# A change to a kernel

A Trainium2 kernel in raw Bass. Each change is traced through the code before it is run; then its result is given, and at the end why.

## The inputs

From the reference program:

~~~python
D_MODEL = 1024
BATCH = 1
SEQ = 512
DEPTH = 2
CHUNK = 128
RET_HEADS = 4
RET_QK_DIM = 128
RET_V_DIM = 256
RET_QK_WIDTH = RET_HEADS * RET_QK_DIM
RET_V_WIDTH = RET_HEADS * RET_V_DIM
GMLP_GROUPS = 4
GMLP_WIDTH = D_MODEL
GMLP_GROUP_DIM = GMLP_WIDTH // GMLP_GROUPS
POOL_WINDOWS = (2, 4, 8, 16)
POOL_GROUPS = 4
POOL_WIDTH = D_MODEL
POOL_GROUP_DIM = POOL_WIDTH // POOL_GROUPS
N_BRANCH = 3
BRANCH_WIDTH = D_MODEL
D_FF = 4 * D_MODEL
N_MOD = 6
ROPE_BASE = 10000.0
EPS = 1e-6
SPLITS = (RET_QK_WIDTH, RET_QK_WIDTH, RET_V_WIDTH, RET_V_WIDTH,
          GMLP_WIDTH, GMLP_WIDTH, POOL_WIDTH, N_BRANCH * D_MODEL)
D_IN = 2 * RET_QK_WIDTH + 2 * RET_V_WIDTH + 2 * GMLP_WIDTH + POOL_WIDTH + N_BRANCH * D_MODEL
N_A_LAYERS = DEPTH // 2
N_B_LAYERS = DEPTH - N_A_LAYERS
A_HEADS = 16
A_HEAD_DIM = D_MODEL // A_HEADS
A_QKV_WIDTH = 3 * A_HEADS * A_HEAD_DIM
Q_BLOCK = 128
B_GROUPS = ((128, 1), (512, 4), (2048, 16))
B_N_GROUPS = len(B_GROUPS)
B_HEADS_PER_GROUP = 8
def setup_inputs(seed=0):
    out = dict(first_inputs(seed))
    for name, value in second_inputs(seed + 1).items():
        if name != "x":
            out[name + "_2"] = value
    return out
def setup_inputs(seed=0):
    import zlib
    import numpy as np
    out = dict(_drawn_inputs(seed))
    spreads = {}
    factors = {'norm1': 4.821,
     'norm2': 3.449,
     'bs_gmlp': 2.72,
     'vnorm_gmlp': 8.0,
     'b_pool': 29.19,
     'kv_norm_g_2': 3.232,
     'ffn_conv_b_2': 2.869}
    for name, (base, spread) in spreads.items():
        noise = np.random.default_rng([zlib.crc32(name.encode()), seed]).standard_normal(out[name].shape)
        drawn = base * np.exp(spread * noise) if base else spread * noise
        out[name] = __import__('jax').numpy.asarray(drawn.astype(out[name].dtype))
    for name, factor in factors.items():
        out[name] = (out[name] * factor).astype(out[name].dtype)
    return out
~~~

## The kernel

This version passes the check below. Parts that the changes do not touch are left out, as marked.

~~~python
from contextlib import ExitStack, contextmanager
import numpy as np
import concourse.bass as bass
from concourse import mybir
F32 = mybir.dt.float32
F32R = mybir.dt.float32r
I32 = mybir.dt.int32
ACT = mybir.ActivationFunctionType
ALU = mybir.AluOpType
AX = mybir.AxisListType
P = 128
S = 512
D = 1024
KT = D // P
TT = S // P
LAYERS = 2
R_HEADS, R_V = 4, 256
A_HEADS = 16
FF2 = 2816
SLABS = (8, 8, 6)
EPS = 1e-6
NEG = -1e30
RING = 4
ADA_TICKS = ((0, 1), (2, 3, 4), (5, 6), (7,))
# ... lines 25 to 30 stand in the diff
FIRST_MOD = (8, 0, None, 9, 10, 2, 11, 3, 12, 4, 13, 5, 14, 6, 15, 7)
FIRST_SHIFT = tuple(n for n, m in enumerate(FIRST_MOD) if m is None)
SHIFT_BANK = (3,)
POOL_RESTS = 7
LAYER_TILES = N_ADA + 8 * 8 + 3 * 16 + 4 + 8 * 7
LAYER_BANKS = LAYER_TILES - N_ADA + 4
FFN2_TILES = 2 * sum(SLABS) + 8 * len(SLABS)
# ... lines 38 to 48 left out
W_KV, W_MIX, W_FFN, W_FIN, W_FIN1, W_CW, W_CB, W_BF, W_ALL = 0, 8, 24, 40, 48, 56, 56 + 264, 56 + 352, 56 + 368
UP = 2 * FF2 // P
class Count:
    def __init__(self, start=0):
        self.n, self.off = start, None
    def value(self, back=0):
        return self.n - back if self.off is None else self.off + (self.n - back)
    def next(self, k=1):
        self.n += k
        return self.value()
# ... lines 59 to 73 left out
def build(nc, stream, first, xT, crow, pos, consts, decay, tables, ws, bs, vec2, wf, outT):
    with ExitStack() as ctx:
        def sb(name, shape, dt=F32):
            return ctx.enter_context(nc.sbuf_tensor(name, shape, dt))
        def sem(name):
            return ctx.enter_context(nc.semaphore(name))
        raw = sb("raw", [P, RING, TILE])
        hi = sb("hi", [P, RING, TILE], F32R)
        lo = sb("lo", [P, RING, TILE], F32R)
        x = sb("x", [P, KT, S])
        with nc.sbuf_tensor("hH", [P, KT, S], F32R) as hH, nc.sbuf_tensor("hL", [P, KT, S], F32R) as hL:
            pass
        hF = sb("hF", [P, 2 * KT * S])
        with nc.sbuf_tensor("yH", [P, KT, S], F32R) as yH, nc.sbuf_tensor("yL", [P, KT, S], F32R) as yL:
            pass
        yF = sb("yF", [P, 2 * KT * S])
        with nc.sbuf_tensor("halved", [P, 3 * KT, S], F32R) as halved:
            pass
        act3 = sb("act3", [P, 3 * KT, S])
        halfB, halfA, halfM = halved[:, KT:2 * KT], halved[:, 0:KT], halved[:, 2 * KT:3 * KT]
        A, B, M = act3[:, 0:KT], act3[:, KT:2 * KT], act3[:, 2 * KT:3 * KT]
        st = sb("st", [P, 4, S])
        with nc.sbuf_tensor("tabR", [P, 4, S], F32R) as tabR:
            pass
        tab = sb("tab", [P, 3072])
# ... lines 99 to 104 stand in the diff
        mod = sb("mod", [P, N_ADA])
        geff = sb("geff", [P, 8])
        bpps = sb("bpps", [P, 8])
# ... lines 108 to 112 left out
        pb = ctx.enter_context(nc.psum_tensor("pb", [P, 8, S], F32))
        dec = tab[:, 0:2048].rearrange("p (h s) -> p h s", h=R_HEADS)
        cosT, sinT = tab[:, 2048:2560], tab[:, 2560:3072]
        dist, tri = tab[:, 2048:3072], tab[:, 2560:3072]
# ... lines 117 to 124 stand in the diff
        first_root, first_rows = tab[:, 0:S], tab[:, S:2 * S]
        Mf = act3[:, 2 * KT:3 * KT].rearrange("p k s -> p (k s)")
# ... lines 127 to 138 left out
        lower, upper = slice(0, 64), slice(64, P)
# ... lines 140 to 211 left out
        midH, midL = halved[:, KT:2 * KT], halved[:, 2 * KT:3 * KT]
        quarters = lambda a: a.rearrange("p a (b c) -> p (a b) c", b=2)
        KH, TH = (slice(0, 4), slice(4, KT)), (slice(0, S // 2), slice(S // 2, S))
# ... lines 215 to 217 left out
        tokH = [None, hH[:, KH[0], TH[1]]] + [quarters(halved[:, 4 * n - 8:4 * n - 6]) for n in range(2, 5)]
        tokL = [None, hL[:, KH[0], TH[1]]] + [quarters(halved[:, 4 * n - 6:4 * n - 4]) for n in range(2, 5)]
        e_at = lambda q, i=None: slice(12 + 6 * q, 15 + 6 * q) if i is None else 12 + 6 * q + i - 2
# ... lines 221 to 226 stand in the diff
        r_tok = stat[:, 8:12]
        mcol = sb("mcol", [P, 64])
        negc = sb("negc", [P, 64])
        landed = [sem(f"landed{s}") for s in range(RING)]
        first_in = [sem(f"first_in{n}") for n in range(N_FIRST)]
        shift_full = sem("shift_full")
        hi_ready = sem("hi_ready")
        lo_ready = sem("lo_ready")
        tile_done = sem("tile_done")
        half_full = sem("half_full")
        token_full = sem("token_full")
        bank_free = sem("bank_free")
# ... lines 239 to 275 left out
        h_ready = sem("h_ready")
# ... lines 277 to 280 left out
        t_sums = sem("t_sums")
        t_own = sem("t_own")
        t_hi = sem("t_hi")
        t_lo = sem("t_lo")
        s1_ready = sem("s1_ready")
        w_sums = sem("w_sums")
        e_hi = sem("e_hi")
        e_lo = sem("e_lo")
        p_full = sem("p_full")
        p_kept = sem("p_kept")
        d_ready = sem("d_ready")
        hidden_hi = sem("hidden_hi")
        y_ready = sem("y_ready")
# ... lines 294 to 349 left out
        u_ready = sem("u_ready")
        c_ready = sem("c_ready")
        product = sem("product")
        product_hi = sem("product_hi")
        conv_done = sem("conv_done")
        gated = sem("gated")
# ... lines 356 to 403 left out
        def _(pool):
# ... lines 405 to 429 left out
            def sum_all(double=False, split=False):
# ... lines 431 to 437 left out
                if split:
                    pool.sem_inc(late_added, 1)
# ... lines 440 to 442 left out
                pool.sem_inc(sq_sum, 1)
            def token_sums(l):
# ... lines 445 to 452 left out
                pool.tensor_tensor(t_raw[2], t_raw[2], h_part(1, 0, 0), ALU.add)
# ... lines 454 to 466 stand in the diff
                pool.drain().then_inc(s1_ready, 1)
                pool.tensor_tensor(e2, a21, a11, ALU.subtract)
# ... lines 469 to 474 stand in the diff
                    pool.wait_ge(hi_ready, k + 1)
                    pool.tensor_tensor(lo[:, k], raw[:, k], hi[:, k].bitcast(F32), ALU.subtract)
                    pool.drain().then_inc(lo_ready, 1)
# ... lines 478 to 480 left out
            pool.dma_start(v2[:], vec2).then_inc(vec_in, 16)
            for l in range(LAYERS):
                pool.wait_ge(layer_done, layers.next())
                pool.dma_start(scr[:, 0:512], ws[span(l, 1)].rearrange("a p c -> (a p) c")).then_inc(ws_in, 16)
                pool.dma_start(scr[:, 512:1024], bs[span(l, 1)].to_broadcast([P, 512])).then_inc(ws_in, 16)
                pool.dma_start(Mf[:, 3072:4096], crow.to_broadcast([P, D])).then_inc(c_row_in, 16)
                pool.wait_ge(ws_in, vecs.next(32))
                pool.sem_inc(ws_seen, 1)
# ... lines 489 to 510 left out
            pool.wait_ge(layer_done, 1 + LAYERS)
# ... lines 512 to 528 left out
                    pool.tensor_tensor(late, late, probsA(p, hp, 3), ALU.add)
                pool.drain().then_inc(sT_summed, 1)
# ... lines 531 to 536 stand in the diff
            pool.wait_ge(bank_free, banks.next(12))
            for p in range(B_PAIRS):
# ... lines 539 to 551 left out
            for p in range(B_PAIRS):
                if p >= 2:
                    pool.wait_ge(b_total, p - 1)
                for u in (1, 2):
                    for hp in range(2):
                        pool.wait_ge(bT_exp, 2 * (4 * p + u) + hp + 1)
                        total = summed_B(p, hp)
                        if u == 1:
                            first, second = (yF[:, (2 * n + hp) * S:(2 * n + hp + 1) * S] for n in range(2))
                            pool.tensor_tensor(total, first, second, ALU.add)
                        else:
                            natural = total.rearrange("p (b r) -> p b r", r=4)
                            part = probs_B(u, hp).rearrange("p (r b) -> p b r", r=4)
                            pool.tensor_tensor(natural, natural, part, ALU.add)
                        pool.drain().then_inc(b_summed, 1)
                if p >= 2:
                    pool.wait_ge(b_y_hi, p - 1)
                    pool.tensor_tensor(yBL[:, p - 2], out_B(p - 2)[1], yBH[:, p - 2].bitcast(F32), ALU.subtract)
# ... lines 570 to 575 stand in the diff
            tiles, banks = Count(4), Count()
            h_k, y_k, half_k = Count(), Count(), Count()
            sq, rope, sc, vn, mix = (Count() for _ in range(5))
            qs = Count()
            on, ss, rs, squares, rounded = Count(1), Count(), Count(), Count(), Count()
            pe.sem_inc(tile_done, 4)
            pe.sem_inc(o_full, 1)
# ... lines 583 to 586 left out
            def tile_T(s, aH, aL, ks=KT, ready=None, ada=False, between={}):
                pe.wait_ge(lo_ready, tiles.next(5 if ada and s == 3 else 1))
                pe.wait_ge(bank_free, banks.next())
# ... lines 590 to 620 left out
            def tiles_T(n, aH, aL, ready, ks=KT, peel=False, ada=False, between={}):
                if peel:
                    first_T(aH, aL, ready, ks, between)
                    n -= RING
                    ready = None
                with repeat(pe, n // RING, {tiles: RING + 4 * ada, banks: RING}):
                    for s in range(RING):
                        tile_T(s, aH, aL, ks, ready if s == 0 else None, ada)
# ... lines 629 to 811 left out
            def final_tiles(aH, aL, ks):
# ... lines 813 to 818 left out
                half_tile(2, 6, aH, aL, HALF[1], ks=ks).then_inc(tile_done, 1)
                half_tile(3, 7, aH, aL, HALF[1], ks=ks).then_inc(tile_done, 1)
            def first_tiles_halved(h0):
                for half, c in enumerate(HALF):
                    for k in range(KT):
# ... lines 824 to 829 left out
                        for s in range(3):
                            if half == k == 0:
                                pe.wait_ge(lo_ready, tiles.next())
                                pe.wait_ge(bank_free, banks.next())
                            pe.matmul(pb[:, s, c], hi[:, s, w], hH[:, k, c], start=k == 0, stop=False)
                            pe.matmul(pb[:, s, c], lo[:, s, w], hH[:, k, c], start=False, stop=False)
                        pe.wait_ge(h_ready, h0 + KT * half + k + 1)
                        for s in range(3):
                            ins = pe.matmul(pb[:, s, c], hi[:, s, w], hL[:, k, c], start=False, stop=k == KT - 1)
# ... lines 839 to 877 stand in the diff
                                    start=first and t == 0, stop=last and t == TT - 1)
                return ins
            def late_sums():
                pe.wait_ge(sq_sum, ss.next())
                squares.next(8)
                column_of(0, A[:, 0], True, True).then_inc(summed, 1)
# ... lines 884 to 889 left out
            def late_mean():
# ... lines 891 to 913 left out
            for l in range(LAYERS):
# ... lines 915 to 1013 left out
                h0 = h_k.value()
# ... lines 1015 to 1022 left out
                if l < LAYERS - 1:
                    for n in range(6):
                        tile_T(n % RING, yH, yL, ready=None if n else (y_ready, y_k.value()))
                    last_tiles_halved(yH, yL)
# ... lines 1027 to 1040 stand in the diff
                        final_tiles(midH, midL, n)
                    else:
                        tiles_T(8, midH, midL, (y_ready, y_k.value()), ks=n, peel=True)
                    y_k.next(n)
            h0 = h_k.value()
            h_k.next(8)
            tiles_T(8, hH, hL, (h_ready, h0), peel=True,
                    between={4: first_of_two, 5: second_of_two, KT: lambda: late_spread(True)})
# ... lines 1049 to 1183 left out
                if p + 1 < A_HEADS // 2:
                    sums_A(p)
# ... lines 1186 to 1192 stand in the diff
            pe.wait_ge(r_turned, 1)
            for t in range(TT):
# ... lines 1195 to 1299 left out
            for k in range(3):
                pe.wait_ge(y_ready, y_k.value() + k + 1)
                for s in range(2):
                    if k == 0:
                        pe.wait_ge(lo_ready, tiles.next())
                        pe.wait_ge(bank_free, banks.next(2))
                    for e in range(2):
                        slice_B(s, e, k)
            pe.wait_ge(y_ready, y_k.value() + 4)
# ... lines 1309 to 1313 left out
            for s in range(2, RING):
                pe.wait_ge(lo_ready, tiles.next())
                for e in range(2):
# ... lines 1317 to 1323 stand in the diff
        def _(act):
            split, done, stf = Count(), Count(4), Count()
            land = [Count() for _ in range(RING)]
            ring = {split: RING, done: RING, **{c: 16 for c in land}}
            ada_ring = {**ring, **{c: 32 for c in land}}
            act.sem_inc(bank_free, 4)
            def tick(s, static=None, ada=False):
                s = (s + AHEAD) % RING
                if static is not None and static + AHEAD >= TILES:
                    return
                at_land = land[s].next(16)
                if ada:
                    return
                act.wait_ge(landed[s], at_land)
                act.wait_ge(tile_done, split.next())
                act.activation(hi[:, s], raw[:, s], ACT.Copy).then_inc(hi_ready, 1)
# ... lines 1340 to 1350 left out
            def tiles_T(n, drain, uses_st=True, last=False, peel=False, ada=False, x_steps={}):
                def body(i, first=False):
                    for s in range(RING):
                        t = None if not last else TILES - RING * (n // RING - i) + s
                        if ada:
                            for j in ADA_TICKS[s]:
                                tick(j, ada=j < RING)
                        elif s or not first:
                            tick(s, t)
                        act.wait_ge(tile_done, done.next())
                        drain(i, s)
                if peel:
                    body(0, True)
                    bodies(n // RING - 1, {**({stf: RING} if uses_st else {}), **x_steps}, lambda i: body(i + 1))
                    return
                bodies(n // RING, {**({stf: RING} if uses_st else {}), **x_steps, **(dict(ada_ring) if ada else {})},
                       body, last)
# ... lines 1368 to 1460 left out
                def keep(g, i, bank):
                    at, q = fast_at(l, j, g), g % 2
                    act.wait_ge(p_full, 5 * at + i + 1)
                    act.activation(kept(q, i), pb[:, bank, 0:256], ACT.Copy).then_inc(p_kept, 1)
# ... lines 1465 to 1562 left out
                def drain(i, s):
                    to_st(s, func=ACT.Identity if s % 2 else ACT.Sigmoid)
                tiles_T(16, drain, ada=ada)
            of, means, oa = Count(1), Count(), Count()
            for l in range(LAYERS):
                def drain_to(first, func):
                    def drain(i, s):
                        act.activation(act3[:, at(i * RING + s + first), :], pb[:, s:s + 1], func
                                       ).then_inc(bank_free, 1)
                    return drain
                def drain_tok(first, func):
                    def drain(i, t):
                        act.activation(act3[:, bass.ds(i + first + 2 * t, 1), :], pb[:, t:t + 1], func
                                       ).then_inc(bank_free, 1)
# ... lines 1577 to 1621 left out
                for n in range(KT):
                    s = n % RING
                    tick(s)
                    act.wait_ge(tile_done, done.next())
                    act.wait_ge(y_ready, l * 56 + (8 + n + 1))
                    act.activation(A[:, n], pb[:, s], ACT.Copy).then_inc(bank_free, 1)
                pairs()
                for g in range(4):
                    tick(g)
                    act.wait_ge(tile_done, done.next())
# ... lines 1632 to 1642 left out
                    to_x_halved(mod[:, 0:8])
                else:
# ... lines 1645 to 1679 stand in the diff
                for n in range(8):
                    s = n % RING
# ... lines 1682 to 1685 left out
                    act.activation(halved[:, first + n], st[:, s], ACT.Copy).then_inc(qk_hi, 1)
            split_hi(0)
            act.wait_ge(f_full, 1)
            act.activation(zT[0:32], pb[0:32, 4], ACT.Copy).then_inc(zT_ready, 1)
# ... lines 1690 to 1833 left out
        def _(dve):
# ... lines 1835 to 1851 left out
            def tick(s, static=None, ada=None, width=TILE):
                s = (s + AHEAD) % RING
                if static is not None and static + AHEAD >= TILES:
                    return
                at_land = land[s].next(16)
                if ada is not None:
                    dve.wait_ge(landed[s], at_land)
                    ada_sum(s, ada)
                    return
                dve.wait_ge(hi_ready, split.next())
                dve.tensor_tensor(lo[:, s, 0:width], raw[:, s, 0:width], hi[:, s, 0:width].bitcast(F32), ALU.subtract
                                  ).then_inc(lo_ready, 1)
# ... lines 1864 to 1874 left out
            def tiles_T(n, work, last=False, peel=False, ada=None, from_bank=False):
                def body(i, first=False):
                    for s in range(RING):
                        t = None if not last else TILES - RING * (n // RING - i) + s
                        if ada is not None:
                            for j in ADA_TICKS[s]:
                                if j >= RING or not first:
                                    tick(j, ada=four[:, j:j + 1] if j < RING else None)
                            if s == 1:
                                take(i, ada)
                        elif s or not first:
                            tick(s, t)
                        done.next()
                        if work is None:
                            drained.next()
                        elif from_bank:
                            drained.next()
                            dve.wait_ge(tile_done, done.value())
                            work(i, s)
                        else:
                            dve.wait_ge(bank_free, drained.next())
                            work(i, s)
                if peel:
                    body(0, True)
                    bodies(n // RING - 1, lambda i: body(i + 1), steps={**ring, **lands(2)} if ada is not None else None)
                    return
                bodies(n // RING, body, last, {**ring, **lands(2)} if ada is not None else None)
# ... lines 1902 to 2034 left out
            def add_to_x(n, last=False, gate=None, final=False, peel=False):
                def add(i, s):
                    k = at(i * RING + s)
                    if gate is None:
                        dve.tensor_tensor(x[:, k], pb[:, s:s + 1], x[:, k], ALU.add).then_inc(bank_free, 1)
                    else:
                        dve.scalar_tensor_tensor(x[:, k], pb[:, s:s + 1], mod[:, at(i * RING + s + gate)], x[:, k],
                                                 ALU.mult, ALU.add).then_inc(bank_free, 1)
                    ins = dve.drain()
                    if final:
                        ins.then_inc(x_added, 1)
                tiles_T(n, add, last=last, peel=peel, from_bank=True)
# ... lines 2047 to 2240 left out
            for l in range(LAYERS):
# ... lines 2242 to 2390 left out
                def hidden(i, s):
# ... lines 2392 to 2396 left out
                        dve.sem_inc(st_free, 1)
                tiles_T(8, hidden, peel=True)
                dve.sem_inc(t_go, 1)
# ... lines 2400 to 2402 left out
                if l < LAYERS - 1:
                    first_vectors(l + 1)
                    add_halved(40, geff, mod[:, 0:8])
                    dve.sem_inc(layer_done, 1)
                else:
                    dve.wait_ge(vec_in, 16)
                    dve.tensor_tensor(gain2[:], v2[:, W_FIN1:W_FIN1 + 8], v2[:, W_MIX:W_MIX + 8], ALU.mult)
# ... lines 2410 to 2447 stand in the diff
                        dve.scalar_tensor_tensor(c[:, 1:S], u[:, 0:S - 1], w[1], c[:, 1:S], ALU.mult, ALU.add)
# ... lines 2449 to 2462 stand in the diff
            dve.drain()
            dve.tensor_tensor(wfHL[:, :, 16:32], w3, wfHL[:, :, 0:16].bitcast(F32), ALU.subtract)
# ... lines 2465 to 2737 left out
def kernel(**inputs):
# ... lines 2739 to 2746 left out
        gate = [tiles_t(gates[:, D * n:D * (n + 1)]) for n in range(3)]
        br = [tiles_t(a["w_branch"][l, n]) for n in range(3)]
        wp = a["w_pool"][l].reshape(4, 2, P, 256).transpose(0, 2, 1, 3).reshape(4, P, 512)
        own, late = ada[l], ada[(l + 1) % LAYERS]
# ... lines 2751 to 2757 left out
    def conv_ffn(l):
        up, down, at = tiles_t(a["ffn_w_up_2"][l]), a["ffn_w_down_2"][l], 0
        for n in SLABS:
            yield pairs_of(up[at:at + n], up[at + UP // 2:at + UP // 2 + n])
            yield tiles_t(down[at * P:(at + n) * P])
            at += n
# ... lines 2764 to 2770 left out
    first = np.stack([next(late) if m is None else ada[0][m] for m in FIRST_MOD])
# ... lines 2772 to 2780 left out
    data = {
# ... lines 2782 to 2786 left out
        "ws": np.ascontiguousarray(a["ws_gmlp"].transpose(0, 3, 1, 2).reshape(LAYERS, P, 512)),
        "bs": a["bs_gmlp"].reshape(LAYERS, 512),
# ... lines 2789 to 2795 stand in the diff
    r = run_bass_kernel_spmd(nc, [data], core_ids=[0])
    return np.ascontiguousarray(r.results[0]["outT"].transpose(1, 0, 2).reshape(D, S).T)[None]
~~~

## The check

Each version is built for the chip and then run in the instruction-level simulator with its race detector on. The run must end, and the outputs must be finite and agree with the reference within bounds. A version can fail by a data race, a semaphore race, a deadlock, NaN or inf, wrong values, a read of memory that it has not written, or a refusal by the build. The simulator fills memory that was never written with NaN and refuses most reads of bytes that still belong to an earlier tile.

## Change 1, to the kernel above

~~~diff
--- before.py
+++ after.py
@@ -25,6 +25,8 @@
 AHEAD = RING - 1
 TILE = KT * P
 FAST_SLABS, FAST_GROUPS = (1, 2, 3), 4
+CONV_FAST = (4, 8, 6)
+FAST_1 = 2 * len(FAST_SLABS) * FAST_GROUPS
 N_ADA = 6 * D // P
 N_FIRST = 16
 FIRST_ON_PE = (1,)
@@ -99,6 +101,9 @@
         with nc.sbuf_tensor("scrR", [P, 1280], F32R) as scrR:
             pass
         scr = sb("scr", [P, 1280])
+        with nc.sbuf_tensor("extR", [P, 6, S], F32R) as extR:
+            pass
+        ext = sb("ext", [P, 6, S])
         cst = sb("cst", [P, C_ALL])
         v1 = cst[:, C_VEC:C_VEC + LAYERS * V_ALL]
         v2 = sb("v2", [P, W_ALL])
@@ -117,8 +122,8 @@
         wsT = scr[:, 0:512].rearrange("p (g t) -> p g t", g=4)
         bsb = scr[:, 512:1024].rearrange("p (g t) -> p g t", g=4)
         ident, fold = cst[:, C_ID:C_ID + P], cst[:, C_FOLD:C_FOLD + 16]
-        zT = tab[:, 0:S]
-        rows = tab[:, S:2 * S]
+        zT = tab[:, S:2 * S]
+        rows = tab[:, 0:S]
         ones, causal = cst[:, C_ONES:C_ONES + P], cst[:, C_CAUSAL:C_CAUSAL + P]
         edge = cst[:, C_EDGE:C_EDGE + 64].rearrange("p (g t) -> p g t", g=4)
         epsc, mean_col = cst[:, C_EPS:C_EPS + 1], cst[:, C_MEAN:C_MEAN + 1]
@@ -221,6 +226,20 @@
         eH_at = lambda q, i=None: slice(15 + 6 * q, 18 + 6 * q) if i is None else 15 + 6 * q + i - 2
         kept = lambda q, i: st[:].rearrange("p a s -> p (a s)")[:, (4 * q + i) * 256:(4 * q + i + 1) * 256]
         fast_at = lambda l, j, g: (l * len(FAST_SLABS) + j - 1) * FAST_GROUPS + g
+        flat_hF = hF[:].rearrange("p (i k t) -> p i k t", i=8, k=4)
+        tok_flat = lambda n: (hH, hL)[n][:].rearrange("p k s -> p (k s)").rearrange("p (i k t) -> p i k t", i=4, k=4)
+        c_raw_token = lambda i: flat_hF[:, 4 + i - 1]
+        c_tokH = lambda i: tok_flat(0)[:, i - 1]
+        c_tokL = lambda i: tok_flat(1)[:, i - 1]
+        c_sum = lambda q: act3[:, 4:7] if q else ext[:, 0:3]
+        c_sumL = lambda q: halved[:, 4:7] if q else extR[:, 0:3]
+        c_sumH = lambda q: tabR[:, 1:4] if q else extR[:, 3:6]
+        c_kept = lambda q, i: scr[:, q * S + i * 256:q * S + (i + 1) * 256]
+        c_at = lambda layer, j, m: FAST_1 + layer * sum(CONV_FAST) + sum(CONV_FAST[:j]) + m - (SLABS[j] - CONV_FAST[j])
+        c_tile = lambda layer, j, m: (LAYERS * LAYER_TILES + 32 + layer * (FFN2_TILES + 40)
+                                      + sum(2 * n + KT for n in SLABS[:j]) + 2 * m)
+        c_kept_at = lambda at: 3 * FAST_1 + 4 * (at - FAST_1)
+        c_mid = lambda layer, j, m: 56 * LAYERS + 8 + layer * (sum(SLABS) + 12) + sum(SLABS[:j]) + m
         gain2 = sb("gain2", [P, 8])
         stat2 = sb("stat2", [P, 16])
         r_first, r_resid = stat2[:, 0:4], stat2[:, 8:12]
@@ -454,13 +473,15 @@
                 pool.drain().then_inc(t_sums, 1)
             def weight_sums(l, j, g):
                 n, q = (l + 1) * LAYER_TILES - 64 + 16 * j + 2 * g, g % 2
-                s0, s1 = 2 * q, 2 * q + 1
+                four_sums(fast_at(l, j, g), n, [act3[:, e_at(q, i)] for i in (2, 3, 4)])
+            def four_sums(at, n, sums):
+                s0, s1 = n % RING, n % RING + 1
                 a11, a12, a21, a22 = raw[:, s0, 0:S], raw[:, s0, S:2 * S], raw[:, s1, 0:S], raw[:, s1, S:2 * S]
-                e2, e3, e4 = (act3[:, e_at(q, i)] for i in (2, 3, 4))
+                e2, e3, e4 = sums
                 pool.wait_ge(landed[s0], 16 * (n // RING + 1))
                 pool.wait_ge(landed[s1], 16 * (n // RING + 1))
-                if fast_at(l, j, g) >= 2:
-                    pool.wait_ge(p_full, 5 * (fast_at(l, j, g) - 1))
+                if at >= 2:
+                    pool.wait_ge(p_full, 5 * (at - 1))
                 pool.tensor_tensor(e3, a11, a21, ALU.subtract)
                 pool.drain()
                 pool.tensor_tensor(a21, a21, a22, ALU.add)
@@ -469,6 +490,43 @@
                 pool.drain()
                 pool.tensor_tensor(e4, a12, e2, ALU.subtract)
                 pool.drain().then_inc(w_sums, 1)
+            def conv_tokens(layer):
+                for k in range(4):
+                    a, b = ext[:, 2 * (k % 2)], ext[:, 2 * (k % 2) + 1]
+                    t1, t2, t3, t4 = (c_raw_token(i)[:, k] for i in (1, 2, 3, 4))
+                    pool.tensor_scalar(a, x[:, k], v2[:, W_FFN + 8 * layer + k:W_FFN + 8 * layer + k + 1], None, ALU.mult)
+                    pool.tensor_scalar(b, x[:, k + 4], v2[:, W_FFN + 8 * layer + k + 4:W_FFN + 8 * layer + k + 5], None,
+                                       ALU.mult)
+                    pool.drain()
+                    pool.tensor_tensor(t1, a[:, TH[1]], a[:, TH[0]], ALU.subtract)
+                    pool.tensor_tensor(t3, b[:, TH[1]], a[:, TH[1]], ALU.subtract)
+                    pool.drain()
+                    pool.tensor_tensor(t2, b[:, TH[1]], t1, ALU.subtract)
+                    pool.drain()
+                    pool.tensor_tensor(t4, b[:, TH[0]], t2, ALU.subtract)
+                    pool.drain()
+                pool.sem_inc(t_sums, 1)
+            def conv_pairs(layer):
+                conv_tokens(layer)
+                for j, n in enumerate(SLABS):
+                    first = n - CONV_FAST[j]
+                    def sums_of(m):
+                        e = c_sum(m % 2)
+                        four_sums(c_at(layer, j, m), c_tile(layer, j, m), [e[:, i] for i in range(3)])
+                    def product_of(m):
+                        pool.wait_ge(gated, layer * sum(SLABS) + sum(SLABS[:j]) + m + 1)
+                        p = A[:, 2 * m % RING]
+                        pool.tensor_tensor(p, p, A[:, 2 * m % RING + 1], ALU.mult)
+                        pool.drain().then_inc(product, 1)
+                        pool.wait_ge(product_hi, layer * (sum(SLABS) - 3) + sum(SLABS[:j]) - j + m + 1)
+                        pool.tensor_tensor(midL[:, m], p, midH[:, m].bitcast(F32), ALU.subtract)
+                        pool.drain().then_inc(y_ready, 1)
+                    sums_of(first)
+                    for m in range(first, n):
+                        if m + 1 < n:
+                            sums_of(m + 1)
+                        if m:
+                            product_of(m - 1)
             sq.next(KT)
             for k in range(POOL_RESTS):
                 if k < RING:
@@ -531,6 +589,7 @@
             pool.wait_ge(y_ready, 56 * LAYERS + 8)
             pool.dma_start(dist, tables[:, 0:2 * S]).then_inc(dist_in, 16)
             sum_all(split=True)
+            conv_pairs(0)
             sum_all()
             banks.next(24 + 8 + FFN2_TILES + 12)
             pool.wait_ge(dist_in, 16)
@@ -570,6 +629,7 @@
                     pool.drain().then_inc(y_ready, 1)
             banks.next(12)
             sum_all(split=True)
+            conv_pairs(1)
             sum_last()
         @block.tensor
         def _(pe):
@@ -839,39 +899,54 @@
                             if half and k == KT - 1:
                                 ins.then_inc(tile_done, 1)
                 tile_T(3, hH, hL)
+            ring_part = lambda s, k: [w[:, s, k * S:(k + 1) * S] for w in (hi, lo)]
+            def product_of(out, weights, tokens, first=True):
+                (wH, wL), (aH, aL) = weights, tokens
+                for k in range(4):
+                    w = slice(k * P, (k + 1) * P)
+                    for n, (wP, aP) in enumerate(((wH, aH), (wH, aL), (wL, aH))):
+                        ins = pe.matmul(out, wP[:, w], aP[:, k], start=first and k == n == 0, stop=k == 3 and n == 2,
+                                        skip_group_check=not first)
+                return ins
+            def seven_products(at, q, banks_of, own, token, extra, kept_at, before_token=None, before_upper=None):
+                s0, s1 = 2 * q, 2 * q + 1
+                one_sum, other_sum, upper, lower_sum = (pb[:, b, 0:256] for b in banks_of)
+                pe.wait_ge(lo_ready, tiles.next())
+                pe.wait_ge(bank_free, banks.next(2))
+                product_of(one_sum, ring_part(s0, 0), own(0, 0)).then_inc(p_full, 1)
+                pe.wait_ge(lo_ready, tiles.next())
+                if before_token is not None:
+                    pe.wait_ge(t_lo, before_token)
+                product_of(other_sum, ring_part(s1, 0), token(1)).then_inc(p_full, 1)
+                if before_upper is not None:
+                    pe.wait_ge(y_ready, before_upper)
+                product_of(upper, ring_part(s0, 1), own(1, 0)).then_inc(tile_done, 1)
+                product_of(lower_sum, ring_part(s1, 1), token(4)).then_inc(tile_done, 1)
+                pe.wait_ge(e_lo, at + 1)
+                pe.wait_ge(p_kept, kept_at[0])
+                product_of(one_sum, extra(2), token(2), False).then_inc(p_full, 1)
+                pe.wait_ge(p_kept, kept_at[1])
+                product_of(other_sum, extra(4), own(1, 1), False).then_inc(p_full, 1)
+                pe.wait_ge(p_kept, kept_at[2])
+                product_of(one_sum, extra(3), token(3), False).then_inc(p_full, 1)
             def fast_group(l, j, g):
                 at, q = fast_at(l, j, g), g % 2
-                s0, s1, d0 = 2 * q, 2 * q + 1, 4 + 2 * q
-                one_sum, other_sum = pb[:, s0, 0:256], pb[:, s1, 0:256]
-                quarter = lambda k, t: (hH[:, KH[k], TH[t]], hL[:, KH[k], TH[t]])
-                ring_part = lambda s, k: [w[:, s, k * S:(k + 1) * S] for w in (hi, lo)]
-                extra = lambda i: (halved[:, eH_at(q, i)], halved[:, e_at(q, i)])
-                def product(out, weights, tokens, first=True):
-                    (wH, wL), (aH, aL) = weights, tokens
-                    for k in range(4):
-                        w = slice(k * P, (k + 1) * P)
-                        for n, (wP, aP) in enumerate(((wH, aH), (wH, aL), (wL, aH))):
-                            ins = pe.matmul(out, wP[:, w], aP[:, k], start=first and k == n == 0, stop=k == 3 and n == 2,
-                                            skip_group_check=not first)
-                    return ins
-                pe.wait_ge(lo_ready, tiles.next())
-                pe.wait_ge(bank_free, banks.next(2))
-                product(one_sum, ring_part(s0, 0), quarter(0, 0)).then_inc(p_full, 1)
-                pe.wait_ge(lo_ready, tiles.next())
-                if j == 1 and g == 0:
-                    pe.wait_ge(t_lo, l + 1)
-                product(other_sum, ring_part(s1, 0), (tokH[1], tokL[1])).then_inc(p_full, 1)
-                if g >= 2:
-                    pe.wait_ge(y_ready, y_k.value() + 2 * (g - 1))
-                product(pb[:, d0, 0:256], ring_part(s0, 1), quarter(1, 0)).then_inc(tile_done, 1)
-                product(pb[:, d0 + 1, 0:256], ring_part(s1, 1), (tokH[4], tokL[4])).then_inc(tile_done, 1)
-                pe.wait_ge(e_lo, at + 1)
-                pe.wait_ge(p_kept, 3 * at + 1)
-                product(one_sum, extra(2), (tokH[2], tokL[2]), False).then_inc(p_full, 1)
-                pe.wait_ge(p_kept, 3 * at + 2)
-                product(other_sum, extra(4), quarter(1, 1), False).then_inc(p_full, 1)
-                pe.wait_ge(p_kept, 3 * at + 3)
-                product(one_sum, extra(3), (tokH[3], tokL[3]), False).then_inc(p_full, 1)
+                seven_products(at, q, (2 * q, 2 * q + 1, 4 + 2 * q, 5 + 2 * q),
+                               lambda k, t: (hH[:, KH[k], TH[t]], hL[:, KH[k], TH[t]]),
+                               lambda i: (tokH[i], tokL[i]),
+                               lambda i: (halved[:, eH_at(q, i)], halved[:, e_at(q, i)]),
+                               (3 * at + 1, 3 * at + 2, 3 * at + 3),
+                               l + 1 if j == 1 and g == 0 else None,
+                               y_k.value() + 2 * (g - 1) if g >= 2 else None)
+            def conv_group(layer, j, m):
+                at, q = c_at(layer, j, m), m % 2
+                done_before = c_kept_at(at)
+                seven_products(at, q, (4 + 2 * q, 2 * q + 1, 2 * q, 5 + 2 * q),
+                               lambda k, t: (yH[:, KH[k], TH[t]], yL[:, KH[k], TH[t]]),
+                               lambda i: (c_tokH(i), c_tokL(i)),
+                               lambda i: (c_sumH(q)[:, i - 2], c_sumL(q)[:, i - 2]),
+                               (done_before + 1, done_before + 2, done_before + 4),
+                               LAYERS + layer + 1 if j == 0 else None)
             def column_of(n, a, first, last):
                 for t in range(TT):
                     ins = pe.matmul(pb[:, 4, 4 * n + t:4 * n + t + 1], a[:, t * P:(t + 1) * P], ones[:, 0:1],
@@ -1027,14 +1102,14 @@
                 else:
                     tiles_T(8, yH, yL, (y_ready, y_k.value()))
                 y_k.next(8)
-            def conv_ffn(mean_at, last=False):
+            def conv_ffn(layer, mean_at, last=False):
                 h0 = h_k.value()
                 h_k.next(8)
                 for j, n in enumerate(SLABS):
                     if j == 0:
-                        tiles_T(2 * n, yH, yL, (h_ready, h0), peel=True, between={mean_at: late_mean})
-                    else:
-                        tiles_T(2 * n, yH, yL, None)
+                        tiles_T(2 * (n - CONV_FAST[0]), yH, yL, (h_ready, h0), peel=True, between={mean_at: late_mean})
+                    for m in range(n - CONV_FAST[j], n):
+                        conv_group(layer, j, m)
                     if last and j == len(SLABS) - 1:
                         first_T(midH, midL, (y_ready, y_k.value()), n)
                         tile_T(0, midH, midL, n)
@@ -1186,7 +1261,7 @@
             y_base = [y_k.value()]
             tiles_T(8, hH, hL, (y_ready, y_base[0]), peel=True, between={2: lambda: sums_A(A_HEADS // 2 - 1)})
             y_k.next(8)
-            conv_ffn(4)
+            conv_ffn(0, 4)
             h0 = h_k.value()
             h_k.next(8)
             tiles_T(12, hH, hL, (h_ready, h0), peel=True, between={4: late_sums, 7: late_spread})
@@ -1317,7 +1392,7 @@
                     for k in range(4):
                         ins = slice_B(s, e, k)
                 ins.then_inc(tile_done, 1)
-            conv_ffn(5, last=True)
+            conv_ffn(1, 5, last=True)
             final_mean(1)
             assert tiles.n == TILES + 4, (tiles.n, TILES)
         @block.scalar
@@ -1645,35 +1720,96 @@
                     act.wait_ge(gain_ready, 1)
                     late_tiles(to_late(hH, gain2, double=True))
             cv, us, pr = Count(), Count(), Count()
+            def conv_hi(layer, j, m, part):
+                at, q = c_at(layer, j, m), m % 2
+                if part == 2:
+                    act.wait_ge(w_sums, at + 1)
+                    act.activation(c_sumH(q), c_sum(q), ACT.Copy).then_inc(e_hi, 1)
+                    return
+                s = 2 * q + part
+                act.wait_ge(landed[s], land[s].next(16))
+                if part:
+                    act.wait_ge(s1_ready, at + 1)
+                act.wait_ge(tile_done, split.next())
+                act.activation(hi[:, s], raw[:, s], ACT.Copy).then_inc(hi_ready, 1)
             def conv_ffn(layer):
                 wide_rows()
-                first = 0
                 for j, n in enumerate(SLABS):
+                    first, plain = sum(SLABS[:j]), n - CONV_FAST[j]
                     def gate(m):
                         s = 2 * m % RING + 1
                         act.wait_ge(conv_done, cv.next())
                         act.activation(A[:, s], A[:, s], ACT.Silu).then_inc(gated, 1)
-                    if j:
-                        tick(0)
-                    for i in range(2 * n):
-                        s, m = i % RING, i // 2
-                        done.next()
-                        if i + 1 < 2 * n:
-                            tick((i + 1) % RING)
-                        if i % 2 == 0 and m:
-                            gate(m - 1)
-                        ch = first + m + i % 2 * (FF2 // P)
+                    def step(m, i):
+                        s = 2 * m % RING + i
+                        ch = first + m + i * (FF2 // P)
                         w, b = (v2[:, a + layer * k * UP + ch:a + layer * k * UP + ch + 1] for a, k in (
                             (W_CW + 2 * UP, 3), (W_CB, 1)))
                         act.wait_ge(u_ready, us.next())
                         act.activation(A[:, s], st[:, s], ACT.Identity, scale=w, bias=b).then_inc(c_ready, 1)
+                    def product_rounded(m):
+                        act.wait_ge(product, pr.next())
+                        act.activation(midH[:, m], A[:, 2 * m % RING], ACT.Copy).then_inc(product_hi, 1)
+                    def keep(m, i, to, bank):
+                        act.wait_ge(p_full, 5 * c_at(layer, j, m) + i + 1)
+                        act.activation(to, pb[:, bank, 0:256], ACT.Copy).then_inc(p_kept, 1)
+                    for i in range(2 * plain):
+                        m = i // 2
+                        done.next()
+                        if i + RING < 2 * plain:
+                            tick((i + 1) % RING)
+                        elif i == RING:
+                            act.wait_ge(t_sums, LAYERS + layer + 1)
+                            for t in (1, 2, 3, 4):
+                                act.activation(c_tokH(t), c_raw_token(t), ACT.Copy)
+                            act.drain().then_inc(t_hi, 1)
+                        elif i == RING + 1:
+                            conv_hi(layer, j, plain, 0)
+                            conv_hi(layer, j, plain, 1)
+                        elif i == RING + 2:
+                            conv_hi(layer, j, plain, 2)
                         if i % 2 == 0 and m:
-                            act.wait_ge(product, pr.next())
-                            act.activation(midH[:, m - 1], A[:, 2 * (m - 1) % RING], ACT.Copy).then_inc(product_hi, 1)
+                            gate(m - 1)
+                        step(m, i % 2)
+                        if i % 2 == 0 and m:
+                            product_rounded(m - 1)
+                    for m in range(plain, n):
+                        q = m % 2
+                        s0, s1 = 2 * q, 2 * q + 1
+                        keep(m, 0, c_kept(q, 0), 4 + 2 * q)
+                        if m + 1 < n:
+                            conv_hi(layer, j, m + 1, 0)
+                        else:
+                            tick(1)
+                        keep(m, 1, st[:, s1, TH[1]], s1)
+                        if m + 1 < n:
+                            conv_hi(layer, j, m + 1, 1)
+                        else:
+                            tick(2)
+                        if m:
+                            gate(m - 1)
+                        act.wait_ge(tile_done, done.next(2))
+                        act.activation(st[:, s1, TH[0]], pb[:, 5 + 2 * q, TH[0]], ACT.Copy).then_inc(p_kept, 1)
+                        keep(m, 2, c_kept(q, 1), 4 + 2 * q)
+                        if m + 1 < n:
+                            conv_hi(layer, j, m + 1, 2)
+                        else:
+                            tick(3)
+                        if m:
+                            product_rounded(m - 1)
+                        if m >= 2:
+                            act.wait_ge(y_ready, c_mid(layer, j, m - 1))
+                        step(m, 0)
+                        step(m, 1)
                     gate(n - 1)
-                    first += n
                     if j < len(SLABS) - 1:
-                        tiles_T(8, lambda i, s: None, uses_st=False)
+                        for k in range(KT):
+                            if k < 5:
+                                tick(k % RING)
+                            elif k == 6:
+                                for part in range(3):
+                                    conv_hi(layer, j + 1, 0, part)
+                            act.wait_ge(tile_done, done.next())
             late_rows(double=True)
             ts = Count()
             def split_hi(first):
@@ -2410,38 +2546,33 @@
                     dve.drain().then_inc(gain_ready, 1)
                     late_tiles(lambda k: late_rest(k, hH, hL, gain2), gate=40)
                     dve.sem_inc(layer_done, 1)
-            gt, cr, ph = Count(), Count(), Count()
+            cr = Count()
+            def conv_lo(layer, j, m):
+                at, q = c_at(layer, j, m), m % 2
+                for s in (2 * q, 2 * q + 1):
+                    land[s].next(16)
+                    dve.wait_ge(hi_ready, split.next())
+                    if s == 2 * q:
+                        dve.wait_ge(w_sums, at + 1)
+                    dve.tensor_tensor(lo[:, s], raw[:, s], hi[:, s].bitcast(F32), ALU.subtract).then_inc(lo_ready, 1)
+            def conv_sum_lo(layer, j, m):
+                dve.wait_ge(e_hi, c_at(layer, j, m) + 1)
+                dve.tensor_tensor(c_sumL(m % 2), c_sum(m % 2), c_sumH(m % 2).bitcast(F32), ALU.subtract).then_inc(e_lo, 1)
             def conv_ffn(layer):
                 dve.wait_ge(rooted, roots.next())
                 dve.scalar_tensor_tensor(root_sq, pb[:, 5], -0.5 * EPS, root_sq, ALU.add, ALU.mult)
                 dve.drain()
                 dve.scalar_tensor_tensor(rows, root_sq, 1.5, rows, ALU.add, ALU.mult)
                 dve.drain()
-                first = 0
                 for j, n in enumerate(SLABS):
+                    first, plain = sum(SLABS[:j]), n - CONV_FAST[j]
                     def multiplied(m):
                         s = 2 * m % RING
-                        dve.wait_ge(gated, gt.next())
+                        dve.wait_ge(gated, layer * sum(SLABS) + first + m + 1)
                         dve.tensor_tensor(A[:, s], A[:, s], A[:, s + 1], ALU.mult)
-                    if j:
-                        tick(0)
-                    for i in range(2 * n):
-                        s, m = i % RING, i // 2
-                        drained.next()
-                        dve.wait_ge(tile_done, done.next())
-                        dve.tensor_tensor(st[:, s], pb[:, s], rows, ALU.mult).then_inc(bank_free, 1)
-                        dve.drain().then_inc(u_ready, 1)
-                        if i + 1 < 2 * n:
-                            tick((i + 1) % RING)
-                        if i % 2 == 0 and m:
-                            multiplied(m - 1)
-                            dve.drain().then_inc(product, 1)
-                        if i % 2 and m:
-                            dve.wait_ge(product_hi, ph.next())
-                            dve.tensor_tensor(midL[:, m - 1], A[:, 2 * (m - 1) % RING], midH[:, m - 1].bitcast(F32),
-                                              ALU.subtract)
-                            dve.drain().then_inc(y_ready, 1)
-                        ch = first + m + i % 2 * (FF2 // P)
+                    def taps(m, i):
+                        s = 2 * m % RING + i
+                        ch = first + m + i * (FF2 // P)
                         w = [v2[:, a:a + 1] for a in (W_CW + (layer * 3 + k) * UP + ch for k in range(2))]
                         u, c = st[:, s], A[:, s]
                         dve.wait_ge(c_ready, cr.next())
@@ -2449,14 +2580,80 @@
                         dve.drain()
                         dve.scalar_tensor_tensor(c[:, 2:S], u[:, 0:S - 2], w[0], c[:, 2:S], ALU.mult, ALU.add)
                         ins = dve.drain()
-                        if i % 2:
+                        if i:
                             ins.then_inc(conv_done, 1)
+                    for i in range(2 * plain):
+                        s, m = i % RING, i // 2
+                        drained.next()
+                        dve.wait_ge(tile_done, done.next())
+                        dve.tensor_tensor(st[:, s], pb[:, s], rows, ALU.mult).then_inc(bank_free, 1)
+                        dve.drain().then_inc(u_ready, 1)
+                        if i + RING < 2 * plain:
+                            tick((i + 1) % RING)
+                        elif i == RING + 1:
+                            dve.wait_ge(t_hi, LAYERS + layer + 1)
+                            for t in (1, 2, 3, 4):
+                                ins = dve.tensor_tensor(c_tokL(t), c_raw_token(t), c_tokH(t).bitcast(F32), ALU.subtract)
+                            ins.then_inc(t_lo, 1)
+                        elif i == RING + 2:
+                            conv_lo(layer, j, plain)
+                        elif i == RING + 3:
+                            conv_sum_lo(layer, j, plain)
+                        if i % 2 == 0 and m:
+                            multiplied(m - 1)
+                            dve.drain().then_inc(product, 1)
+                        if i % 2 and m:
+                            dve.wait_ge(product_hi, layer * (sum(SLABS) - 3) + first - j + m)
+                            dve.tensor_tensor(midL[:, m - 1], A[:, 2 * (m - 1) % RING], midH[:, m - 1].bitcast(F32),
+                                              ALU.subtract)
+                            dve.drain().then_inc(y_ready, 1)
+                        taps(m, i % 2)
+                    for m in range(plain, n):
+                        at, q = c_at(layer, j, m), m % 2
+                        s0, s1 = 2 * q, 2 * q + 1
+                        if m + 1 < n:
+                            conv_lo(layer, j, m + 1)
+                        else:
+                            tick(1)
+                            tick(2)
+                        dve.wait_ge(p_kept, c_kept_at(at) + 4)
+                        dve.wait_ge(tile_done, done.next(2))
+                        dve.wait_ge(p_full, 5 * at + 4)
+                        u = st[:, s0]
+                        dve.tensor_tensor(u.rearrange("p (t s) -> p t s", t=2), pb[:, s0:s1 + 1, 0:256],
+                                          scr[:, q * S:(q + 1) * S].rearrange("p (t s) -> p t s", t=2), ALU.add)
+                        dve.drain()
+                        dve.tensor_tensor(u, u, rows, ALU.mult)
+                        dve.drain().then_inc(u_ready, 1)
+                        if m + 1 < n:
+                            conv_sum_lo(layer, j, m + 1)
+                        else:
+                            tick(3)
+                        dve.wait_ge(p_full, 5 * at + 5)
+                        xs, u = pb[:, 4 + 2 * q, 0:256], st[:, s1]
+                        xx = bass.AP(xs.tensor, xs.offset, [xs.ap[0], (0, 2), (1, 256)])
+                        both = u.rearrange("p (t s) -> p t s", t=2)
+                        dve.tensor_tensor(both, xx, both, ALU.add).then_inc(bank_free, 2)
+                        dve.drain()
+                        dve.tensor_tensor(u, u, rows, ALU.mult)
+                        dve.drain().then_inc(u_ready, 1)
+                        drained.next(2)
+                        taps(m, 0)
+                        taps(m, 1)
                     multiplied(n - 1)
                     dve.drain()
+                    dve.wait_ge(y_ready, c_mid(layer, j, n - 1))
                     halves(A[:, 2 * (n - 1) % RING], midH[:, n - 1], midL[:, n - 1])
-                    first += n
                     if j < len(SLABS) - 1:
-                        add_to_x(8)
+                        for k in range(KT):
+                            if k < 5:
+                                tick(k % RING)
+                            elif k == 6:
+                                conv_lo(layer, j + 1, 0)
+                                conv_sum_lo(layer, j + 1, 0)
+                            drained.next()
+                            dve.wait_ge(tile_done, done.next())
+                            dve.tensor_tensor(x[:, k], pb[:, k % RING], x[:, k], ALU.add).then_inc(bank_free, 1)
             dve.wait_ge(tab_in, 32)
             w3 = wfraw.rearrange("p (k n) -> p k n", k=KT)
             dve.tensor_copy(wfHL[:, :, 0:16], w3)
@@ -2789,7 +2986,7 @@
         "vec2": vec2,
         "wf": np.ascontiguousarray(w[:, 3072:].reshape(KT, P, 16).transpose(1, 0, 2).reshape(P, 128)),
     }
-    nc = bacc.Bacc("TRN2", target_bir_lowering=False, num_devices=1)
+    nc = bacc.Bacc("TRN2", target_bir_lowering=False, num_devices=1, dynamic_dma_scratch_size=4096)
     args = [nc.dram_tensor(n, v.shape, mybir.dt.from_np(v.dtype), kind="ExternalInput").ap() for n, v in data.items()]
     out = nc.dram_tensor("outT", (P, KT, S), F32, kind="ExternalOutput").ap()
     build(nc, *args, out)
~~~

### Trace

1. Hunks in order.
 - Constants CONV_FAST = (4, 8, 6) and FAST_1 = 24.
 - `ext` [P,6,S], aliased as `extR`.
 - `zT` and `rows` swap halves of `tab[:, 0:1024]`.
 - Views over hF, act3, halved, tabR and scr, plus index formulas.
 - Pool: `four_sums`, `conv_tokens`, `conv_pairs`, called before the later sums.
 - PE: `seven_products`, shared by `fast_group` and the new `conv_group`. Banks 0-7, p_full, p_kept, e_lo, t_lo.
 - ACT and DVE: conv_ffn rewritten into plain tiles and groups.
 - The builder gets `dynamic_dma_scratch_size=4096`.

2. Space. `ext` adds 6·512·4 = 12288 bytes per partition. The Trainium skill's SBUF page gives a 16 KiB descriptor scratch; 4096 leaves 12288 bytes back. The net growth is zero. `extR` is allocated and released just before `ext`, so it aliases the same bytes.

3. Do the views collide? `flat_hF` is 8·4·256 = 8192 columns, all of hF. Raw tokens take blocks 4..7, which are hL's first four blocks, so `c_tokL` is in place and `c_tokH` lies in hH. `c_sumL` is in place over `c_sum` for both q. `c_sumH(1)` is tab columns 512:2048; `rows` is now 0:512 and `dist` is 2048:3072, so neither is hit. A in the convolution uses slots 0..3 and `c_sum(1)` uses 4..6. midH and midL are halved 8:24. These are disjoint.

4. Is the algebra right? Pool forms T1 = B12−B11, T3 = B22−B12, T2 = B22−T1 and T4 = B21−T2 (`a` is x[k], `b` is x[k+4]). Weights are S3 = a11−a21, S1 = a21+a22, S2 = S1−a11, S4 = a12−S2. Channel one, first half: bank 2q (a12·B21) plus kept a11·B11. Second half: bank 2q+1 (S1·T1 + S4·B22) plus the kept one_sum after S2·T2. The other channel: final one_sum plus a22·T4, and plus S1·T1. T4's sign is already negated, so addition is right. All four quarters agree with the product.

5. Is the token scratch safe? Pool reads x only after `sum_all(split=True)`, which consumes squares of the finished x. ACT waits `t_sums`, DVE waits `t_hi`, PE waits `t_lo` at LAYERS+layer+1. The fast layers contribute LAYERS increments by PE's wait of l+1. DVE's first write of x in the slab comes after its own t_hi wait. v2 is loaded by a pool DMA without a printed pool wait beside the new read, but pool waits `layer_done, 1 + LAYERS`, and DVE raises that after `wait_ge(vec_in, 16)`. Closed.

6. Slot accounting, j=0. Three tiles are ahead. Plain i=0..3 ticks tiles 3+1..7; i=5 does conv_hi for tiles 8 and 9 (slots 0, 1), requiring tiles 4 and 5 done. DVE takes them at i=6, after hi_ready and w_sums. Group m=4 splits tiles 10, 11; m=7 ticks tiles 16, 17, 18. The down projection ticks 19..23 at k=0..4 and at k=6 splits tiles 24, 25 for the next slab's m=0. Every tile is split once on each engine.

7. Refill against pool's sums: pool changes raw[s1] in place, ACT's copy of s1 waits `s1_ready`, and DVE's lo of s0 waits `w_sums` ahead of s1. Sum buffers: c_at(0,0,4)=24, then 28, 36, and 42 in layer 1, all even with q=0. The wait p_full ≥ 5·(at−1) means that group at−2 has finished.

8. PSUM. Group m=4 uses banks 4, 1, 0, 5. `banks.next(2)` reaches tile 9, hence tile 5 is drained, so banks 0 and 1 are free. Bank 5 was read by DVE for rows earlier in its stream. ACT's earlier work precedes c_ready for tile 4, which DVE waits for before draining tile 5. Group 5 uses 6, 3, 2, 7. Does any reader meet a writer? ACT's copy of bank 4+2q before the second sum is covered by kept+1, bank 2q+1 by kept+2, and the one_sum copy by kept+4. ACT's order is keep 0, keep 1, lower, keep 2: four increments, matching `c_kept_at` = 72+4·(at−24). DVE waits kept+4, p_full 5at+4, and 5at+5 before the last bank; its `bank_free, 2` follows all reads. The partial sums live in a bank with no other group, so has_written stays set there.

9. Products across engines. j=0: DVE multiplies m=0,1,2 (plain loop), pool 3..6, DVE 7. The first pool product waits gated ≥ 4, needing taps(3,1), which follow DVE's third y_ready increment; the increments are therefore ordered. ACT's product wait is also in order. product_hi reaches 7, 14, 19 per layer; pool's value sum−j+m+1 gives 4 for m=3 and 8 for j=1, m=0. These agree.

10. Reuse of A and st. ACT's step(m) overwrites A slots of m−2; it waits y_ready ≥ c_mid(m−1), i.e. product m−2 complete. For m=0 of a later slab, DVE waits c_mid(n−1) before `halves`, and its later u_ready orders ACT. Writes of st[s1] for m follow gate(m−2), hence the taps. scr is reused only after u_ready of m−2.

11. Could it hang? Middle group m=5: pool sums for 6 need p_full 125 and tiles 12, 13 landed, whose slots were released by lo of 8, 9. PE's group 24 gets e_lo from DVE i=7 and p_kept from ACT m=4. ACT's product_rounded(3) needs pool's product 3, issued before sums_of(6), and gated 4 comes earlier in the same ACT iteration. Last group m=7: DVE tick(1), tick(2) wait for ACT ticks after keep 0 and keep 1, which need only group 27's first two products. No cycle. At k=6, conv_lo needs tiles 20 and 21 done and landed 24, 25, met by k=1, 2 ticks.

12. Layer 1 uses offsets FFN2_TILES+40 and 22+12. The tiles and y increments between the two convolutions stand in omitted lines, as does the definition of `root_sq`, and as do `wfHL` and other scr users; the printed lines cannot settle these.

13. Weighing. No printed fault was found. The riskiest new access is the reuse of one_sum's bank with four p_kept increments, closed by `(done_before + 1, done_before + 2, done_before + 4)`. The residual risk is the layer-1 offsets and hidden users of scr and tab. The forecast is a pass.

Verdict before the run: it passes the check (chance of passing: 77 in 100).

### Result

The version passed the check. It also gave the right result on a Trainium2 chip.

## Why change 1 passed

A near version failed with a data race:

~~~text
PsumBankConflict: PSUM bank conflict (core 0): PE WRITE(pb) and the earlier DVE READ(pb) both use PSUM bank 2, partitions 0-31, and nothing orders them: the earlier instruction is DVE instruction #2041 and engine PE is only synchronized with DVE instructions through #2040.
Prior Instruction I-26687 : DVE TensorTensor wait:S[p_full]>=140 out=[dt.float32@st_set+1536:[[2048, 128], [1, 512]]] in=[dt.float32@pb_set+1024:[[4096, 128], [0, 2], [1, 256]], dt.float32@st_set+1536:[[2048, 128], [1, 512]]] op=AluOpType.add  update:S[bank_free]++1
[cut]
~~~

From that version to this one (the hunks that bear on the fault; one other is left out):

~~~diff
--- before.py
+++ after.py
@@ -909,7 +909,7 @@
                                         skip_group_check=not first)
                 return ins
-            def seven_products(at, q, own, token, extra, kept_at, before_token=None, before_upper=None):
-                s0, s1, d0 = 2 * q, 2 * q + 1, 4 + 2 * q
-                one_sum, other_sum = pb[:, s0, 0:256], pb[:, s1, 0:256]
+            def seven_products(at, q, banks_of, own, token, extra, kept_at, before_token=None, before_upper=None):
+                s0, s1 = 2 * q, 2 * q + 1
+                one_sum, other_sum, upper, lower_sum = (pb[:, b, 0:256] for b in banks_of)
                 pe.wait_ge(lo_ready, tiles.next())
                 pe.wait_ge(bank_free, banks.next(2))
@@ -921,6 +921,6 @@
                 if before_upper is not None:
                     pe.wait_ge(y_ready, before_upper)
-                product_of(pb[:, d0, 0:256], ring_part(s0, 1), own(1, 0)).then_inc(tile_done, 1)
-                product_of(pb[:, d0 + 1, 0:256], ring_part(s1, 1), token(4)).then_inc(tile_done, 1)
+                product_of(upper, ring_part(s0, 1), own(1, 0)).then_inc(tile_done, 1)
+                product_of(lower_sum, ring_part(s1, 1), token(4)).then_inc(tile_done, 1)
                 pe.wait_ge(e_lo, at + 1)
                 pe.wait_ge(p_kept, kept_at[0])
@@ -942,5 +942,5 @@
                 at, q = c_at(layer, j, m), m % 2
                 done_before = c_kept_at(at)
-                seven_products(at, q,
+                seven_products(at, q, (4 + 2 * q, 2 * q + 1, 2 * q, 5 + 2 * q),
                                lambda k, t: (yH[:, KH[k], TH[t]], yL[:, KH[k], TH[t]]),
                                lambda i: (c_tokH(i), c_tokL(i)),
@@ -1777,5 +1777,5 @@
                         q = m % 2
                         s0, s1 = 2 * q, 2 * q + 1
-                        keep(m, 0, c_kept(q, 0), s0)
+                        keep(m, 0, c_kept(q, 0), 4 + 2 * q)
                         if m + 1 < n:
                             conv_hi(layer, j, m + 1, 0)
@@ -1791,5 +1791,5 @@
                         act.wait_ge(tile_done, done.next(2))
                         act.activation(st[:, s1, TH[0]], pb[:, 5 + 2 * q, TH[0]], ACT.Copy).then_inc(p_kept, 1)
-                        keep(m, 2, c_kept(q, 1), s0)
+                        keep(m, 2, c_kept(q, 1), 4 + 2 * q)
                         if m + 1 < n:
                             conv_hi(layer, j, m + 1, 2)
@@ -2620,9 +2620,7 @@
                         dve.wait_ge(tile_done, done.next(2))
                         dve.wait_ge(p_full, 5 * at + 4)
-                        z, y, u = pb[:, 4 + 2 * q, 0:256], pb[:, s1, 0:256], st[:, s0]
-                        zy = bass.AP(z.tensor, z.offset, [z.ap[0], (y.offset - z.offset, 2), (1, 256)])
-                        dve.tensor_tensor(u.rearrange("p (t s) -> p t s", t=2), zy,
-                                          scr[:, q * S:(q + 1) * S].rearrange("p (t s) -> p t s", t=2), ALU.add
-                                          ).then_inc(bank_free, 1)
+                        u = st[:, s0]
+                        dve.tensor_tensor(u.rearrange("p (t s) -> p t s", t=2), pb[:, s0:s1 + 1, 0:256],
+                                          scr[:, q * S:(q + 1) * S].rearrange("p (t s) -> p t s", t=2), ALU.add)
                         dve.drain()
                         dve.tensor_tensor(u, u, rows, ALU.mult)
@@ -2633,8 +2631,8 @@
                             tick(3)
                         dve.wait_ge(p_full, 5 * at + 5)
-                        xs, u = pb[:, s0, 0:256], st[:, s1]
+                        xs, u = pb[:, 4 + 2 * q, 0:256], st[:, s1]
                         xx = bass.AP(xs.tensor, xs.offset, [xs.ap[0], (0, 2), (1, 256)])
                         both = u.rearrange("p (t s) -> p t s", t=2)
-                        dve.tensor_tensor(both, xx, both, ALU.add).then_inc(bank_free, 1)
+                        dve.tensor_tensor(both, xx, both, ALU.add).then_inc(bank_free, 2)
                         dve.drain()
                         dve.tensor_tensor(u, u, rows, ALU.mult)
~~~

The easiest place to break was the handover from a seven-product group to the plain tile that next takes its bank. PE tiles wait for `bank_free` one count at a time, so each count must mean that the bank about to be overwritten has been read.

In the near version the group's first DVE add read bank `4 + 2 * q` and bank `s1`, and raised `bank_free` by 1. Bank `s0` still held `xs`, read only after `p_full` reached `5 * at + 5`. The message names that read: 140 = 5·27 + 5, so `at` is 27, layer 0, m = 7, q = 1, and `pb_set+1024` is bank 2. The next plain tile in bank 2 is likely tile 18 of the down projection. Its count needs 15 releases: 14 from tiles 0 to 13 and the group's first one. It could therefore write bank 2 before #2041 had read it.

Here `conv_group` passes `(4 + 2 * q, 2 * q + 1, 2 * q, 5 + 2 * q)`. The late sum sits in bank 6, banks 2 and 3 are read by the first add, and `dve.tensor_tensor(both, xx, both, ALU.add).then_inc(bank_free, 2)` releases only after the last read. The deciding rule, that such accesses to one bank must be ordered, comes from the message and the Trainium skill's PSUM page.

The trace in hindsight. The forecast was right. Step 8 decided it: it found that the double release "follows all reads", which is what the near version lacked, though it did not run the first down-projection tiles against that count. Step 6 says "Three tiles are ahead"; before i = 0 four are (0 to 3), since `tick((i + 1) % RING)` there works on slot (1 + 3) % 4 = 0, tile 4. Its later tile numbers stand. Step 13 calls the four `p_kept` increments the riskiest access; the near run points to the `bank_free` release. Step 12 rested on left-out lines, and step 5 partly on the left-out lines of `sum_all`. The pass settles the doubts about layer 1 offsets and hidden users of `scr` and `tab` for this check; the chip run gave the right result too.

To carry over. When a group of products spans several PSUM banks but shares a release counter with one-bank tiles, check for each single increment which bank the next tile will overwrite, and that every read of that bank comes before it.
